# Expert phase: low-part split of the down weights moved to GpSimd for the smaller tile sizes, and the wait for the output scatter moved to the next tile

A Trainium2 kernel in raw Bass, reviewed for correctness before it was run.

## The reference

~~~python
import math
import jax, jax.numpy as jnp
from jax import lax
import numpy as np
D_MODEL = 1024
BATCH = 1
SEQ = 2048
DEPTH = 1
HEAD_DIM = 64
ATTN_GROUPS = ((128, 1), (512, 4), (2048, 16))
N_ATTN_GROUPS = len(ATTN_GROUPS)
HEADS_PER_GROUP = 8
N_ATTN_HEADS = N_ATTN_GROUPS * HEADS_PER_GROUP
ATTN_OUT_WIDTH = HEADS_PER_GROUP * HEAD_DIM
QKV_WIDTH = 3 * N_ATTN_HEADS * HEAD_DIM
BLOCK = 128
REL_BUCKETS = 32
REL_MAX_DIST = 2048
SSM_WIDTH = D_MODEL // 2
SSM_GROUP = 16
SSM_GROUPS = SSM_WIDTH // SSM_GROUP
SSM_STATE = 64
IN_WIDTH = QKV_WIDTH + SSM_WIDTH + 2 * D_MODEL
N_EXPERTS = 32
TOP_K = 4
D_FF = D_MODEL
SWIGLU_LIMIT = 7.0
SWIGLU_ALPHA = 1.702
EPS = 1e-6
kernel_name = "hybrid_dilated_attn_s5_moe_block"
def rms_norm(x, g):
    xf = x.astype(jnp.float32)
    y = xf * lax.rsqrt(jnp.mean(xf * xf, axis=-1, keepdims=True) + EPS) * g.astype(jnp.float32)
    return y.astype(x.dtype)
def head_rms_norm(t, g):
    tf = t.astype(jnp.float32)
    return tf * lax.rsqrt(jnp.mean(tf * tf, axis=-1, keepdims=True) + EPS) * g.astype(jnp.float32)[:, None, :]
def rel_bucket_np(dist):
    max_exact = REL_BUCKETS // 2
    d = np.maximum(dist, 1).astype(np.float32)
    large = max_exact + (np.log(d / max_exact) / math.log(REL_MAX_DIST / max_exact)
                         * (REL_BUCKETS - max_exact)).astype(np.int32)
    large = np.minimum(large, REL_BUCKETS - 1)
    return np.where(dist < max_exact, dist, large).astype(np.int32)
def dilated_window_attention(q, k, v, bias_table, window, dilation):
    b, s, h, dh = q.shape
    span = window // dilation
    L = s // dilation
    blk = min(BLOCK, L)
    nblk = -(-L // blk)
    Lp = nblk * blk
    def to_blocks(t):
        t = t.reshape(b, L, dilation, h, dh).transpose(0, 2, 1, 3, 4).reshape(b * dilation, L, h, dh)
        t = jnp.pad(t, ((0, 0), (0, Lp - L), (0, 0), (0, 0)))
        return t.reshape(b * dilation, nblk, blk, h, dh)
    def with_prev(t):
        prev = jnp.pad(t, ((0, 0), (1, 0), (0, 0), (0, 0), (0, 0)))[:, :-1]
        return jnp.concatenate([prev, t], axis=2)
    qb = to_blocks(q)
    kc = with_prev(to_blocks(k))
    vc = with_prev(to_blocks(v))
    qi = np.arange(blk)[:, None]
    ki = np.arange(2 * blk)[None, :]
    steps = qi + blk - ki
    band = (steps >= 0) & (steps <= span)
    key_pos = np.arange(nblk)[:, None] * blk - blk + np.arange(2 * blk)[None, :]
    mask = band[None] & (key_pos >= 0)[:, None, :]
    bucket = rel_bucket_np(np.clip(steps, 0, None) * dilation)
    bias = jnp.transpose(bias_table[bucket], (2, 0, 1)).astype(jnp.float32)
    logits = jnp.einsum('nbqhd,nbkhd->nbhqk', qb, kc) + bias
    logits = jnp.where(mask[None, :, None], logits, -jnp.inf)
    m = jnp.max(logits, axis=-1, keepdims=True)
    p = jnp.exp(logits - m)
    den = jnp.sum(p, axis=-1)
    o = jnp.einsum('nbhqk,nbkhd->nbqhd', p, vc) / jnp.transpose(den, (0, 1, 3, 2))[..., None]
    lse = jnp.transpose(m[..., 0] + jnp.log(den), (0, 1, 3, 2))
    o = o.reshape(b, dilation, Lp, h, dh)[:, :, :L].transpose(0, 2, 1, 3, 4).reshape(b, s, h, dh)
    lse = lse.reshape(b, dilation, Lp, h)[:, :, :L].transpose(0, 2, 1, 3).reshape(b, s, h)
    return o, lse
def s5_ssm(u, a_re, a_im, log_dt, b_re, b_im, c_re, c_im, d_skip):
    bsz, s, _ = u.shape
    uf = u.astype(jnp.float32).reshape(bsz, s, SSM_GROUPS, SSM_GROUP)
    lam = lax.complex(a_re.astype(jnp.float32), a_im.astype(jnp.float32))
    dt = jnp.exp(log_dt.astype(jnp.float32))[:, None]
    a_bar = jnp.exp(lam * dt)
    b_mat = lax.complex(b_re.astype(jnp.float32), b_im.astype(jnp.float32))
    b_bar = ((a_bar - 1.0) / lam)[..., None] * b_mat
    bu = jnp.einsum('bsgc,gnc->bsgn', uf.astype(jnp.complex64), b_bar)
    a_full = jnp.broadcast_to(a_bar, bu.shape)
    def combine(earlier, later):
        a1, b1 = earlier
        a2, b2 = later
        return a2 * a1, a2 * b1 + b2
    _, states = lax.associative_scan(combine, (a_full, bu), axis=1)
    c_mat = lax.complex(c_re.astype(jnp.float32), c_im.astype(jnp.float32))
    y = jnp.einsum('bsgn,gcn->bsgc', states, c_mat).real
    y = y + d_skip.astype(jnp.float32).reshape(SSM_GROUPS, SSM_GROUP) * uf
    return y.reshape(bsz, s, SSM_WIDTH).astype(u.dtype)
def moe_ffn(h, w_router, b_router, w_gu, b_gu, w_down, b_down):
    b, s, d = h.shape
    t = h.reshape(-1, d)
    logits = (t @ w_router + b_router).astype(jnp.float32)
    top_v, top_i = lax.top_k(logits, TOP_K)
    gates = jax.nn.softmax(top_v, axis=-1)
    flat_e = top_i.reshape(-1)
    order = jnp.argsort(flat_e)
    e_sorted = flat_e[order]
    tok = order // TOP_K
    xs = t[tok]
    sizes = jnp.bincount(flat_e, length=N_EXPERTS).astype(jnp.int32)
    gu = lax.ragged_dot(xs, w_gu, sizes) + b_gu[e_sorted]
    x_glu = jnp.minimum(gu[:, :D_FF], SWIGLU_LIMIT)
    x_lin = jnp.clip(gu[:, D_FF:], -SWIGLU_LIMIT, SWIGLU_LIMIT)
    act = x_glu * jax.nn.sigmoid(SWIGLU_ALPHA * x_glu) * (x_lin + 1.0)
    out = lax.ragged_dot(act, w_down, sizes) + b_down[e_sorted]
    out = out * gates.reshape(-1)[order][:, None].astype(out.dtype)
    y = jnp.zeros_like(t).at[tok].add(out)
    return y.reshape(b, s, d)
def setup_inputs(seed: int = 0) -> dict:
    key = jax.random.key(seed)
    ks = jax.random.split(key, 26)
    f32 = jnp.float32
    L = DEPTH
    nrm = lambda k, shape, scale: jax.random.normal(k, shape, f32) * scale
    n_idx = jnp.arange(SSM_STATE, dtype=f32)
    return {
        "x": nrm(ks[0], (BATCH, SEQ, D_MODEL), 1.0),
        "g_mix": 1.0 + nrm(ks[1], (L, D_MODEL), 0.02),
        "w_in": nrm(ks[2], (L, D_MODEL, IN_WIDTH), D_MODEL ** -0.5),
        "q_gain": 1.0 + nrm(ks[3], (L, N_ATTN_GROUPS, HEAD_DIM), 0.02),
        "k_gain": 1.0 + nrm(ks[4], (L, N_ATTN_GROUPS, HEAD_DIM), 0.02),
        "rel_bias": nrm(ks[5], (REL_BUCKETS, N_ATTN_HEADS), 0.5),
        "ssm_a_re": -0.5 + nrm(ks[6], (L, SSM_GROUPS, SSM_STATE), 0.01),
        "ssm_a_im": math.pi * n_idx + nrm(ks[7], (L, SSM_GROUPS, SSM_STATE), 0.01),
        "ssm_log_dt": jax.random.uniform(ks[8], (L, SSM_GROUPS), f32, math.log(1e-3), math.log(1e-1)),
        "ssm_b_re": nrm(ks[9], (L, SSM_GROUPS, SSM_STATE, SSM_GROUP), (2 * SSM_GROUP) ** -0.5),
        "ssm_b_im": nrm(ks[10], (L, SSM_GROUPS, SSM_STATE, SSM_GROUP), (2 * SSM_GROUP) ** -0.5),
        "ssm_c_re": nrm(ks[11], (L, SSM_GROUPS, SSM_GROUP, SSM_STATE), (2 * SSM_STATE) ** -0.5),
        "ssm_c_im": nrm(ks[12], (L, SSM_GROUPS, SSM_GROUP, SSM_STATE), (2 * SSM_STATE) ** -0.5),
        "ssm_d": nrm(ks[13], (L, SSM_WIDTH), 1.0),
        "w_glu": nrm(ks[14], (L, SSM_WIDTH, SSM_WIDTH), SSM_WIDTH ** -0.5),
        "b_glu": nrm(ks[15], (L, SSM_WIDTH), 0.01),
        "w_attn_proj": nrm(ks[16], (L, ATTN_OUT_WIDTH, D_MODEL), ATTN_OUT_WIDTH ** -0.5),
        "w_ssm_proj": nrm(ks[17], (L, SSM_WIDTH, D_MODEL), SSM_WIDTH ** -0.5),
        "w_out": nrm(ks[18], (L, D_MODEL, D_MODEL), D_MODEL ** -0.5),
        "g_ffn": 1.0 + nrm(ks[19], (L, D_MODEL), 0.02),
        "w_router": nrm(ks[20], (L, D_MODEL, N_EXPERTS), D_MODEL ** -0.5),
        "b_router": nrm(ks[21], (L, N_EXPERTS), 0.01),
        "w_gate_up": nrm(ks[22], (L, N_EXPERTS, D_MODEL, 2 * D_FF), D_MODEL ** -0.5),
        "b_gate_up": nrm(ks[23], (L, N_EXPERTS, 2 * D_FF), 0.01),
        "w_down": nrm(ks[24], (L, N_EXPERTS, D_FF, D_MODEL), D_FF ** -0.5),
        "b_down": nrm(ks[25], (L, N_EXPERTS, D_MODEL), 0.01),
    }
def reference(x, g_mix, w_in, q_gain, k_gain, rel_bias, ssm_a_re, ssm_a_im, ssm_log_dt,
              ssm_b_re, ssm_b_im, ssm_c_re, ssm_c_im, ssm_d, w_glu, b_glu, w_attn_proj,
              w_ssm_proj, w_out, g_ffn, w_router, b_router, w_gate_up, b_gate_up, w_down, b_down):
    b, s, _ = x.shape
    for l in range(DEPTH):
        h = rms_norm(x, g_mix[l])
        proj = h @ w_in[l]
        qkv = proj[..., :QKV_WIDTH].reshape(b, s, 3, N_ATTN_GROUPS, HEADS_PER_GROUP, HEAD_DIM)
        u = proj[..., QKV_WIDTH:QKV_WIDTH + SSM_WIDTH]
        gate_a = proj[..., QKV_WIDTH + SSM_WIDTH:QKV_WIDTH + SSM_WIDTH + D_MODEL]
        gate_b = proj[..., QKV_WIDTH + SSM_WIDTH + D_MODEL:]
        q = head_rms_norm(qkv[:, :, 0], q_gain[l]) * (HEAD_DIM ** -0.5)
        k = head_rms_norm(qkv[:, :, 1], k_gain[l])
        v = qkv[:, :, 2].astype(jnp.float32)
        outs, lses = [], []
        for gi, (window, dilation) in enumerate(ATTN_GROUPS):
            table = rel_bias[:, gi * HEADS_PER_GROUP:(gi + 1) * HEADS_PER_GROUP]
            o_g, lse_g = dilated_window_attention(q[:, :, gi], k[:, :, gi], v[:, :, gi], table, window, dilation)
            outs.append(o_g)
            lses.append(lse_g)
        w_den = jax.nn.softmax(jnp.stack(lses, axis=0), axis=0)
        attn = jnp.einsum('gbsh,gbshd->bshd', w_den, jnp.stack(outs, axis=0))
        y_a = attn.reshape(b, s, ATTN_OUT_WIDTH).astype(x.dtype) @ w_attn_proj[l]
        y_s = s5_ssm(u, ssm_a_re[l], ssm_a_im[l], ssm_log_dt[l], ssm_b_re[l], ssm_b_im[l],
                     ssm_c_re[l], ssm_c_im[l], ssm_d[l])
        y_s = jax.nn.gelu(y_s)
        y_s = y_s * jax.nn.sigmoid(y_s @ w_glu[l] + b_glu[l])
        y_b = y_s @ w_ssm_proj[l]
        mixed = jax.nn.sigmoid(gate_a) * y_a + jax.nn.sigmoid(gate_b) * y_b
        x = x + mixed @ w_out[l]
        h2 = rms_norm(x, g_ffn[l])
        x = x + moe_ffn(h2, w_router[l], b_router[l], w_gate_up[l], b_gate_up[l], w_down[l], b_down[l])
    return x
_drawn_inputs = setup_inputs
def setup_inputs(seed=0):
    import zlib
    import numpy as np
    out = dict(_drawn_inputs(seed))
    spreads = {}
    factors = {'g_mix': 2.929,
     'q_gain': 4.985,
     'k_gain': 5.45,
     'ssm_a_re': 200.0,
     'b_glu': 26.072,
     'b_gate_up': 8.0,
     'b_down': 22.792,
     'ssm_a_im': 21.805,
     'ssm_log_dt': 22.867,
     'ssm_b_re': 28.334,
     'ssm_b_im': 31.744,
     'ssm_c_re': 32.056,
     'ssm_c_im': 31.592,
     'b_router': 4.238}
    for name, (base, spread) in spreads.items():
        noise = np.random.default_rng([zlib.crc32(name.encode()), seed]).standard_normal(out[name].shape)
        drawn = base * np.exp(spread * noise) if base else spread * noise
        out[name] = __import__('jax').numpy.asarray(drawn.astype(out[name].dtype))
    for name, factor in factors.items():
        out[name] = (out[name] * factor).astype(out[name].dtype)
    return out
~~~

## The kernel before

This version passed the check below.

Parts that the change does not touch are left out, as marked.

~~~python
from contextlib import ExitStack
import numpy as np
import concourse.bass as bass
from concourse import mybir
ALU = mybir.AluOpType
ACT = mybir.ActivationFunctionType
AX = mybir.AxisListType
F32 = mybir.dt.float32
F32R = mybir.dt.float32r
I32 = mybir.dt.int32
U32 = mybir.dt.uint32
ds = bass.ds
P = 128
D = 1024
KD = D // P
S = 2048
NT = S // P
DH = 64
GROUPS = ((128, 1), (512, 4), (2048, 16))
HG = 8
AW = HG * DH
NFT = AW // P
QKV = 3 * len(GROUPS) * AW
EPS = 1e-6
CH = 512
NCH = S // CH
NBLK = CH // P
MASKED = 1e30
BUCKETS, MAX_DIST = 32, 2048
STEPS_W = 384
RW = DH + 2
SW = 512
SG, SC, SN = 32, 16, 64
PAIRS = SG // 2
TS = 16
NC = S // TS
NE = 32
TOPK = 4
FF = 1024
NF = FF // P
SIZES = (384, 336, 320, 304, 288, 272, 256, 240, 224, 208, 192, 176, 160)
LARGE, HALF = SIZES[0], 256
POOL_SPLIT = 0
NK = len(SIZES)
NGT = LARGE // P
REGION = -(-S // LARGE) * LARGE
SLOTS = NE * REGION + LARGE
DUMP = S + LARGE
TW = 3 + NK
TILES = 2 * NE + 2
LIMIT, ALPHA = 7.0, 1.702
class Tools:
    used = []
    def __init__(self, nc, ctx, tag):
        self.nc, self.ctx, self.tag, self.taken, self.cleared = nc, ctx, tag, [], []
        ctx.callback(self.give_back)
    def sb(self, name, shape, dt=F32):
        return self.ctx.enter_context(self.nc.sbuf_tensor(f"{self.tag}_{name}", list(shape), dt))
    def ps(self, name, shape=(P, 512), dt=F32):
        return self.ctx.enter_context(self.nc.psum_tensor(f"{self.tag}_{name}", list(shape), dt))
    def sem(self, name):
        self.taken.append(self.nc.alloc_semaphore(f"{self.tag}_{name}"))
        return self.taken[-1]
    def give_back(self):
        for sem in self.cleared:
            self.nc.release_semaphore(sem)
        Tools.used = Tools.used + self.taken
    def clear_used(self, pool):
        for sem in Tools.used:
            pool.sem_clear(sem)
        self.cleared, Tools.used = Tools.used, []
    def sems(self, names):
        return [self.sem(n) for n in names.split()]
class Steps:
    def __init__(self, eng, sem, base=0):
        self.eng, self.sem, self.base, self.n = eng, sem, base, 0
    def __call__(self, ins):
        self.n += 1
        ins.then_inc(self.sem, 1)
        self.eng.wait_ge(self.sem, self.base + self.n)
def stop_until(eng, sem, value, tick):
    eng.wait_ge(sem, value)
    eng.sem_inc(tick, 1)
def on_rows(row, n):
    return row.rearrange("(a w) -> a w", a=1).to_broadcast([n, row.shape[0]])
# ... lines 86 to 101 left out
def project(nc, x, g_row, w_in, ident, ssm, rel_bias, onehot, prm, rho, s5_d, rows_d, rep_d, u_d, qkv_d, gate_d,
            pads, fills):
    XR, RAW, RING, OR, OB = 3, 4, 9, 3, 6
    MAPS, TABLES, BIAS = 3, 6, 9
    HALVINGS = 10
    TWO_PI = 2 * np.pi
# ... lines 108 to 110 left out
    ROUND = 1.5 * 2.0 ** 23
    BP = 4
    NG = len(GROUPS)
    CONST, CONST_AT = 10, (3, 6, 9, 12)
    W, OM, KT = TS * SC, (TS + 1) * SC, TS * SC // P
    a_re, a_im, log_dt, b_re, b_im, c_re, c_im, d_skip = ssm
    tab_d, cpad_d, inT_d, first_d = s5_d
    U, V, Q, GATE = "u", "v", "q", "gate"
# ... lines 119 to 122 left out
    NM = len(mats)
    NS = NM * KD
    with ExitStack() as ctx:
# ... lines 126 to 193 left out
        with nc.Block() as block:
# ... lines 195 to 492 left out
            def _(dve):
# ... lines 494 to 511 left out
                def low(b):
                    for h in range(2):
                        part = (slice(None), slice(4 * h, 4 * h + 4), slice(b * P, (b + 1) * P))
                        dve.wait_ge(hh_ready, 2 * b + h + 1)
                        tt(hl[part], pt[h][:, :].rearrange("p (k n) -> p k n", k=4), hh[part].bitcast(F32),
                           ALU.subtract).then_inc(hl_ready, 1)
                def split(s):
                    dve.wait_ge(wh_ready, s + 1)
                    tt(wl[:, s % RING, :], landed(s)[0][:, :], wh[:, s % RING, :].bitcast(F32), ALU.subtract).then_inc(
                        wl_ready, 1)
                def leave(n):
# ... lines 523 to 705 left out
def s5(nc, u_d, ident, rho, s5_d, y_out, loads):
    tab_d, cpad_d, inT_d, first_d = s5_d
    BP = 4
    NB = PAIRS // BP
    W = TS * SC
    KT = W // P
    JT = TS // KT
    with ExitStack() as ctx:
# ... lines 714 to 739 left out
        with nc.Block() as block:
            @block.sync
            def _(sp):
# ... lines 743 to 767 left out
                def store(b):
                    sp.wait_ge(o_saved, 4 * (b + 1))
                    sp.dma_start(y_out[:, b, :], yT[b % 2][:, :]).then_inc(y_stored[b % 2], 16)
                load_tok(0)
                load_maps(0)
# ... lines 773 to 985 left out
def attention(nc, qkv_d, gains, rep_d, ident, pieces, spare, early, rows0, y_src, att_d):
    NB, PR = 6, 3
    AO = 4
# ... lines 989 to 991 left out
    NBL = len(blocks)
    PB = HG // 2
    NU = NBL * PB
    with ExitStack() as ctx:
# ... lines 996 to 1023 left out
        with nc.Block() as block:
# ... lines 1025 to 1057 left out
            def _(pool):
# ... lines 1059 to 1061 left out
                for n in range(NBL):
# ... lines 1063 to 1067 left out
                    if n % 2 and n // 2 < len(pieces):
# ... lines 1069 to 1072 left out
                        pool.wait_ge(high, r + 1)
                        pool.tensor_tensor(l, raw[r % PR][:, :], h.bitcast(F32), ALU.subtract).then_inc(low, 1)
            @block.tensor
            def _(pe):
# ... lines 1077 to 1209 left out
def mix(nc, ident, yT_d, att_d, gate_d, weights, b_glu, w_out, spare, early, rows0, x_rows, mixed_d):
    KA = AW // P
    NO = D // P
    NG = len(GROUPS)
    COMBINE_AT, TURN_AT, SPLIT_AT = ((2, 3, 4, 5), (0, 1, 3, 4)), ((3, 4, 5, 6), (1, 3, 4, 5)), (1, 0)
    GLU_AT = {2: (0, 1), 4: (2, 3)}
    GATED_AT, LOAD_AT = (3, 5), ((2, 3, 4, 5), (1, 2, 4, 5))
    GR, MR, OB = 3, 3, 4
    with ExitStack() as ctx:
# ... lines 1219 to 1245 left out
        with nc.Block() as block:
# ... lines 1247 to 1429 left out
            def _(dve):
                tt = dve.tensor_tensor
                def split_y(c):
                    for k in range(KA):
                        dve.wait_ge(yh_ready, KA * c + k + 1)
                        tt(yl[c % 2][:, k, :], y[:, k, :], yh[c % 2][:, k, :].bitcast(F32), ALU.subtract).then_inc(yl_ready, 1)
                def gate(c, f):
                    dve.wait_ge(sig, KA * c + f + 1)
                    tt(y[:, f, :], y[:, f, :], sg[f % 2][:, :], ALU.mult).then_inc(gated, 1)
                def split_gated(c):
                    for k in range(KA):
                        dve.wait_ge(y2h_ready, KA * c + k + 1)
                        tt(yl[c % 2][:, k, :], y[:, k, :], yh[c % 2][:, k, :].bitcast(F32), ALU.subtract).then_inc(
                            y2l_ready, 1)
                chain = Steps(dve, step)
# ... lines 1445 to 1475 left out
                def save(n):
                    part_ = (slice(None), slice(None), slice(n % NBLK * P, (n % NBLK + 1) * P))
                    z = n // NBLK % 2
                    dve.wait_ge(ah_ready, n + 1)
                    tt(al[z][part_], pt[n % 2][:, :, :], ah[z][part_].bitcast(F32), ALU.subtract).then_inc(al_ready, 1)
                def weighed(t):
                    r = t % GR
# ... lines 1483 to 1539 left out
def route(nc, x, mixed_d, w, early, g_row, w_router, b_router, ident, upper, ones, acc_d, h2_d, slots_d,
          table_d):
    with ExitStack() as ctx:
# ... lines 1543 to 1583 left out
        with nc.Block() as block:
# ... lines 1585 to 1600 left out
            def _(act):
# ... lines 1602 to 1622 left out
                def split(t, i, z, first=False):
# ... lines 1624 to 1627 left out
                    act.activation(mh[z][:, :], mt[z][:, :], ACT.Copy).then_inc(mh_ready, 1)
                def tile(i, z, more):
                    t = 2 * i + z
                    normalise(t + 1, 1 - z)
# ... lines 1632 to 1739 left out
            def _(dve):
# ... lines 1741 to 1745 left out
                FRONT, PER = 2, 13
# ... lines 1747 to 1763 left out
                def split(t, z):
                    dve.wait_ge(mh_ready, t + 1)
                    tt(ml[z][:, :], mt[z][:, :], mh[z][:, :].bitcast(F32), ALU.subtract).then_inc(ml_ready, 1)
                def choose(t, z, chain, more=False):
                    dve.wait_ge(lg_mm, t + 2)
# ... lines 1769 to 1793 left out
                    if more:
                        split(t + 3, 1 - z)
                def tile(i, z, more):
                    t = 2 * i + z
                    chain = Steps(dve, step, FRONT + PER * t)
# ... lines 1799 to 1801 left out
                for k in range(KD):
                    dve.wait_ge(wh_ready, k + 1)
                    tt(wl[:, k, :], w[:, k, :], wh[:, k, :], ALU.subtract).then_inc(wl_ready, 1)
                    if k in (0, KD - 1):
                        split(k // (KD - 1), k // (KD - 1))
# ... lines 1807 to 1828 left out
                chain(tsc(two[:, :], rest[:, :], float(LARGE), None, ALU.is_gt))
                chain(stt(over[:, :], rest[:, :], -float(HALF), two[:, :], ALU.add, ALU.mult))
                chain(tt(rest[:, :], rest[:, :], over[:, :], ALU.subtract))
                tt(above[:, :, :], by_class(rest), limits, ALU.is_gt)
                chain(tt(before[:, :, :], by_class(over), limits, ALU.is_gt))
                chain(tt(above[:, :, :], above[:, :, :], before[:, :, :], ALU.add))
                tt(both[:, 0, :], above[:, 0, :], full[:, :], ALU.add)
                chain(tt(both[:, 1:, :], above[:, 1:, :], above[:, 0:NK - 1, :], ALU.subtract))
                chain(dve.tensor_tensor_scan(flat(upto), junk[:, 0:NK * NE], flat(both), 0.0, ALU.mult, ALU.add))
                tt(end[:, :], upto[:, :, NE - 1], ecol[:, 0:NK], ALU.subtract)
                chain(tsc(flat(before), flat(upto), row[:, :], None, ALU.is_le))
                chain(dve.tensor_reduce(ei[:, :], flat(before), AX.X, ALU.add))
                chain(tt(flat(before), flat(before), flat(upto), ALU.mult))
                chain(dve.tensor_reduce(nth[:, :], flat(before), AX.X, ALU.max))
                tt(nth[:, :], row[:, :], nth[:, :], ALU.subtract)
                chain(tsc(above[:, 0, 0:NK - 1], ecol[:, 1:NK], float(NE), ei[:, :], ALU.mult, ALU.is_le))
                chain(dve.tensor_reduce(kind[:, :], above[:, 0, 0:NK - 1], AX.X, ALU.add))
                tsc(later[:, :], kind[:, :], 1.0, None, ALU.is_ge)
                tsc(whole[:, :], kind[:, :], float(SIZES.index(HALF)), None, ALU.is_equal)
                chain(stt(own[:, :], kind[:, :], -float(NE), ei[:, :], ALU.mult, ALU.add))
                tsc(full[:, :], full[:, :], later[:, :], float(LARGE), ALU.mult, ALU.mult)
# ... lines 1850 to 1852 left out
                chain(tt(pair[:, :], pair[:, :], whole[:, :], ALU.mult))
                chain(stt(at[:, :], nth[:, :], 1.0, pair[:, :], ALU.subtract, ALU.mult))
                tsc(tab_i[:, TW - 1:TW].bitcast(F32), at[:, :], float(LARGE - HALF), float(LARGE), ALU.mult, ALU.add)
                chain(tt(whole[:, :], later[:, :], whole[:, :], ALU.subtract))
                tsc(two[:, :], two[:, :], whole[:, :], float(HALF), ALU.mult, ALU.mult)
                chain(tsc(later[:, :], later[:, :], float(HALF - LARGE), float(LARGE), ALU.mult, ALU.add))
                chain(tt(full[:, :], full[:, :], two[:, :], ALU.add))
                tt(nth[:, :], nth[:, :], later[:, :], ALU.mult)
# ... lines 1861 to 1869 left out
def experts(nc, ident, w_gu, b_gu, w_down, b_down, h2_d, acc_d, slots_d, table_d):
    RAW = 4
    G3 = LARGE // P
    B6 = 2 * G3
    with ExitStack() as ctx:
        t_ = Tools(nc, ctx, "ex")
        tab = t_.sb("tab", [1, TILES * TW], I32)
        wg = [t_.sb(f"wg{r}", [P, KD, 2, P]) for r in range(RAW)]
        wd = [t_.sb(f"wd{r}", [P, D]) for r in range(RAW)]
        wgh, wgl = ([t_.sb(f"{n}{z}", [P, KD, 2, P], F32R) for z in range(2)] for n in ("wgh", "wgl"))
        wdh, wdl = ([t_.sb(f"{n}{z}", [P, D], F32R) for z in range(2)] for n in ("wdh", "wdl"))
        nxt, cur = (t_.sb(n, [P, G3, 2], I32) for n in ("nxt", "cur"))
        lim = t_.sb("lim", [P, 1], I32)
        pos, inside = (t_.sb(n, [P, G3]) for n in ("pos", "inside"))
        xg = t_.sb("xg", [P, G3, D])
        xs = t_.sb("x", [P, 2, KD, LARGE], F32R)
        xh, xl = xs[:, 0, :, :], xs[:, 1, :, :]
# ... lines 1887 to 1889 left out
        ath, atl = ([t_.sb(f"{n}{z}", [P, LARGE], F32R) for z in range(2)] for n in ("ath", "atl"))
        part = [t_.sb(f"part{j}", [P, HALF]) for j in range(2)]
        y = t_.sb("y", [P, G3, D])
        down = [t_.ps(f"d{n}") for n in range(B6)]
        gu = [t_.ps(f"g{j}") for j in range(2)]
        wg_in = [t_.sem(f"wg_in{r}") for r in range(RAW)]
        wd_in = [t_.sem(f"wd_in{r}") for r in range(RAW)]
        (tab_in, sl0_in, b_in, bd_in, wgh_ready, wgl_ready, wdh_ready, wdl_ready, gu_mm, down_mm, gu_read, act_ready, clip, sig,
         part_ready, summed, lower, prod, at_step, turned, xh_ready, xl_ready, sl_in, g_in, cur_ready, b_ready, y_ready, y_scaled, y_out,
         y_free, pos_ready, lim_in, inside_ready) = t_.sems(
            "tab_in sl0_in b_in bd_in wgh_ready wgl_ready wdh_ready wdl_ready gu_mm down_mm gu_read act_ready clip sig "
            "part_ready summed lower prod at_step turned xh_ready xl_ready sl_in g_in cur_ready b_ready y_ready y_scaled y_out "
            "y_free pos_ready lim_in inside_ready")
        tick = t_.sem("tick")
        def numbers(eng):
            eng.wait_ge(tab_in, 16)
# ... lines 1906 to 1912 left out
        def stacked(g, size):
            return size - g * P <= P // 2
        def on_pool(size):
            return size <= POOL_SPLIT
        with nc.Block() as block:
            @block.sync
            def _(sp):
                def expert(i):
                    return sp.value_load(tab[0:1, ds(i * TW, 1)], min_val=0, max_val=NE - 1)
                def weights(e, f):
                    r = f % RAW
                    sp.dma_start(wg[r][:, :, :, :], w_gu[ds(e, 1), f].rearrange("o p k j n -> (o p) k j n")).then_inc(
                        wg_in[r], 16)
                    sp.dma_start(wd[r][:, :], w_down[ds(e, 1), f * P:(f + 1) * P, :].rearrange("o p n -> (o p) n")).then_inc(
                        wd_in[r], 16)
                def biases(e):
                    sp.dma_start(bin_[:, :], b_gu[ds(e, 1)].rearrange("o p n -> (o p) n")).then_inc(b_in, 16)
                sp.dma_start(tab[:, :], table_d.rearrange("a b -> (a b)").rearrange("(o n) -> o n", o=1)).then_inc(tab_in, 16)
                sp.wait_ge(tab_in, 16)
                base = sp.value_load(tab[0:1, 1:2], min_val=0, max_val=NE * REGION)
                sp.dma_start(nxt[:, :, :], slots_d[ds(base, LARGE), :].rearrange("(g p) w -> p g w", p=P)).then_inc(sl0_in, 16)
                e = expert(0)
                weights(e, 0)
                biases(e)
                n = numbers(sp)[-1]
                sp.wait_ge(g_in, 16 * G3)
                for f in range(1, RAW):
                    weights(e, f)
                with sp.Fori(0, n) as i:
                    e = expert(i)
                    for f in range(NF - RAW):
                        sp.wait_ge(wgl_ready, NF * i + f + 1)
                        sp.wait_ge(wdl_ready, NF * i + f + 1)
                        weights(e, f + RAW)
                    sp.wait_ge(y_ready, B6 * i + B6)
                    sp.dma_start(bd[:, :], b_down[ds(e, 1), :].to_broadcast([P, D])).then_inc(bd_in, 16)
                    e = expert(i + 1)
                    sp.wait_ge(b_ready, i + 1)
                    biases(e)
                    for f in range(RAW):
                        sp.wait_ge(wgl_ready, NF * i + NF - RAW + f + 1)
                        sp.wait_ge(wdl_ready, NF * i + NF - RAW + f + 1)
                        weights(e, f)
                for r in range(RAW):
                    sp.wait_ge(wg_in[r], n * (16 * NF // RAW) + 16)
                    sp.wait_ge(wd_in[r], n * (16 * NF // RAW) + 16)
                stop_until(sp, b_in, n * 16 + 16, tick)
            @block.gpsimd
            def _(pool):
                pool.sem_inc(y_free, 1)
                pool.iota(pos[:, :], [[P, G3]], base=0, channel_multiplier=1,
                          allow_small_or_imprecise_dtypes=True).then_inc(pos_ready, 1)
                def limit(i):
                    pool.dma_start(lim[:, :], table_d[ds(i, 1), TW - 1:TW].to_broadcast([P, 1])).then_inc(lim_in, 16)
                def fetch(i, ng, first=False):
                    if first:
                        pool.wait_ge(sl0_in, 16)
                    else:
                        base = pool.value_load(tab[0:1, ds(i * TW + 1, 1)], min_val=0, max_val=NE * REGION)
                        pool.dma_start(nxt[:, :, :], slots_d[ds(base, LARGE), :].rearrange("(g p) w -> p g w", p=P)).then_inc(
                            sl_in, 16)
                        limit(i)
                        stop_until(pool, sl_in, 16 * i, tick)
                        stop_until(pool, turned, B6 * i, tick)
                    for g in range(ng):
                        pool.indirect_dma_start(
                            out=xg[:, g, :], out_offset=None, in_=h2_d,
                            in_offset=bass.IndirectOffsetOnAxis(ap=nxt[:, g, 0:1].bitcast(U32), axis=0)).then_inc(
                                g_in, 16 if g < ng - 1 else 16 * (1 + G3 - ng))
                def tile(i, ng):
                    stop_until(pool, g_in, 16 * G3 * i + 16 * G3, tick)
                    stop_until(pool, lim_in, 16 * i + 16, tick)
                    pool.tensor_copy(cur[:, :, 0], nxt[:, :, 0])
                    pool.tensor_scalar(inside[:, :], pos[:, :], lim[:, :].bitcast(F32), None, ALU.is_lt).then_inc(inside_ready, 1)
                    stop_until(pool, inside_ready, i + 1, tick)
                    pool.tensor_tensor(cur[:, :, 1].bitcast(F32), nxt[:, :, 1].bitcast(F32), inside[:, :],
                                       ALU.mult).then_inc(cur_ready, 1)
                    stop_until(pool, cur_ready, i + 1, tick)
                    fetch(i + 1, ng)
                    for g in range(ng):
                        stop_until(pool, y_scaled, G3 * i + g + 1, tick)
                        pool.indirect_dma_start(
                            out=acc_d, out_offset=bass.IndirectOffsetOnAxis(ap=cur[:, g, 0:1].bitcast(U32), axis=0),
                            in_=y[:, g, :], in_offset=None, compute_op=ALU.add).then_inc(
                                y_out, 16 if g < ng - 1 else 16 * (1 + G3 - ng))
                    pool.wait_ge(y_out, 16 * G3 * i + 16 * G3)
                    pool.sem_inc(y_free, 1)
                pool.wait_ge(pos_ready, 1)
                fetch(0, G3, True)
                limit(0)
                ends = numbers(pool)
                t_.clear_used(pool)
                for k, size in enumerate(SIZES):
                    with pool.Fori(ends[k - 1] if k else 0, ends[k]) as i:
                        tile(i, -(-size // P))
                pool.wait_ge(g_in, ends[-1] * (16 * G3) + 16 * G3)
                pool.wait_ge(lim_in, ends[-1] * 16 + 16)
            @block.tensor
            def _(pe):
                pe.sem_inc(down_mm, 1)
                ends = numbers(pe)
                def turn(i, b, nb):
                    g, h = divmod(b, 2)
                    if b >= 2:
                        pe.wait_ge(xl_ready, B6 * i + b - 1)
                    for k in range(4):
                        last = pe.transpose(gu[b % 2][:, k * P:(k + 1) * P],
                                            xg[:, g, (4 * h + k) * P:(4 * h + k + 1) * P], ident[:, :])
                    last.then_inc(turned, counts_for(b, nb))
                def gate_up(i, f, size):
                    pe.wait_ge(wgl_ready, NF * i + f + 1)
                    if f == 0:
                        pe.wait_ge(xl_ready, B6 * i + B6)
                    h, l = wgh[f % 2], wgl[f % 2]
                    for j in range(2):
                        if f:
                            pe.wait_ge((clip, gu_read)[j], NF * i + f)
                        for k in range(KD):
                            if two_halves(size):
                                pe.matmul(gu[j][:, 0:2 * size].rearrange("p (r n) -> p r n", r=2), h[:, k, j, :],
                                          xs[:, :, k, 0:size], start=(k == 0), stop=False)
                            else:
                                for x in (xh, xl):
                                    pe.matmul(gu[j][:, 0:size], h[:, k, j, :], x[:, k, 0:size],
                                              start=(k == 0 and x is xh), stop=False)
                            last = pe.matmul(gu[j][:, 0:size], l[:, k, j, :], xh[:, k, 0:size], start=False,
                                             stop=(k == KD - 1))
                        last.then_inc(gu_mm, 1)
                def down_product(i, f, g, ng, size):
                    if g == 0:
                        pe.wait_ge(wdl_ready, NF * i + f + 1)
                        pe.wait_ge(act_ready, 2 * NF * i + 2 * f + 2)
                        if f == 0:
                            pe.wait_ge(y_ready, B6 * i + B6)
                    z = f % 2
                    for h in range(2):
                        if stacked(g, size):
                            for m, w in ((P, wdh), (P // 2, wdl)) if f == 0 else ((P // 2, wdl), (P, wdh)):
                                last = pe.matmul(down[2 * g + h][0:m, :], ath[z][:, g * P:g * P + m],
                                                 w[z][:, h * 512:(h + 1) * 512], start=(f == 0 and m == P),
                                                 stop=(f == NF - 1 and m == P))
                            continue
                        for a, w in ((ath, wdh), (ath, wdl), (atl, wdh)):
                            last = pe.matmul(down[2 * g + h][:, :], a[z][:, g * P:(g + 1) * P],
                                             w[z][:, h * 512:(h + 1) * 512], start=(f == 0 and a is ath and w is wdh),
                                             stop=(f == NF - 1 and a is atl))
                    if g == ng - 1:
                        last.then_inc(down_mm, 1)
                def tile(i, size):
                    ng = -(-size // P)
                    gate_up(i, 0, size)
                    for f in range(1, NF):
                        gate_up(i, f, size)
                        for g in range(ng):
                            down_product(i, f - 1, g, ng, size)
                    pe.wait_ge(g_in, 16 * G3 * i + 32 * G3)
                    pe.wait_ge(gu_read, NF * i + NF)
                    for g in range(ng):
                        turn(i + 1, 2 * g, 2 * ng)
                        turn(i + 1, 2 * g + 1, 2 * ng)
                        down_product(i, NF - 1, g, ng, size)
                pe.wait_ge(g_in, 16 * G3)
                for b in range(B6):
                    turn(0, b, B6)
                for k, size in enumerate(SIZES):
                    with pe.Fori(ends[k - 1] if k else 0, ends[k]) as i:
                        tile(i, size)
            @block.scalar
            def _(act):
                ends = numbers(act)
                def split_gate_up(i, f, free=None):
                    if free is not None:
                        act.wait_ge(gu_mm, free)
                    act.wait_ge(wg_in[f % RAW], 16 * (NF // RAW) * i + 16 * (f // RAW) + 16)
                    act.activation(flat(wgh[f % 2][:, :, :, :]), flat(wg[f % RAW][:, :, :, :]), ACT.Copy).then_inc(
                        wgh_ready, 1)
                def split_down(i, f, free=None):
                    if free is not None:
                        act.wait_ge(down_mm, free)
                    act.wait_ge(wd_in[f % RAW], 16 * (NF // RAW) * i + 16 * (f // RAW) + 16)
                    act.activation(wdh[f % 2][:, :], wd[f % RAW][:, :], ACT.Copy).then_inc(wdh_ready, 1)
                def save_x(i, nb):
                    for b in range(nb):
                        g, h = divmod(b, 2)
                        act.wait_ge(turned, B6 * i + b + 1)
                        act.activation(xh[:, 4 * h:4 * h + 4, g * P:(g + 1) * P],
                                       gu[b % 2][:, :].rearrange("p (k n) -> p k n", k=4),
                                       ACT.Copy).then_inc(xh_ready, counts_for(b, nb))
                def scale(i, ng):
                    act.wait_ge(cur_ready, i + 1)
                    for g in range(ng):
                        act.wait_ge(y_ready, B6 * i + B6 + (2 * g + 2 if g < ng - 1 else B6))
                        act.activation(y[:, g, :], y[:, g, :], ACT.Copy, scale=cur[:, g, 1:2].bitcast(F32)).then_inc(
                            y_scaled, 1 if g < ng - 1 else 1 + G3 - ng)
                def tile(i, size):
                    def upper_half(f, j):
                        if two_halves(size):
# ... lines 2110 to 2112 left out
                        else:
                            act.sem_inc(part_ready, 1)
                    act.wait_ge(b_ready, i + 1)
                    for f in range(NF):
# ... lines 2117 to 2124 left out
                        di, nf = divmod(f + 1, NF)
                        split_down(i + di, nf, NF * i + f + 1)
                    scale(i, -(-size // P))
                split_gate_up(0, 0)
                save_x(0, B6)
                split_down(0, 0)
                split_gate_up(0, 1)
                for k, size in enumerate(SIZES):
                    with act.Fori(ends[k - 1] if k else 0, ends[k]) as i:
                        tile(i, size)
            @block.vector
            def _(dve):
                tt, tsc, stt = dve.tensor_tensor, dve.tensor_scalar, dve.scalar_tensor_tensor
                dve.sem_inc(y_ready, B6)
                ends = numbers(dve)
                def split_gate_up(s, z, r):
                    dve.wait_ge(wgh_ready, s + 1)
                    tt(flat(wgl[z][:, :, :, :]), flat(wg[r][:, :, :, :]), flat(wgh[z][:, :, :, :]).bitcast(F32),
                       ALU.subtract).then_inc(wgl_ready, 1)
                def split_down(s, z, r):
                    dve.wait_ge(wdh_ready, s + 1)
                    tt(wdl[z][:, :], wd[r][:, :], wdh[z][:, :].bitcast(F32), ALU.subtract).then_inc(wdl_ready, 1)
                def save_x(i, nb):
                    for b in range(nb):
                        g, h = divmod(b, 2)
                        part = (slice(None), slice(4 * h, 4 * h + 4), slice(g * P, (g + 1) * P))
                        dve.wait_ge(xh_ready, B6 * i + b + 1)
                        tt(xl[part], gu[b % 2][:, :].rearrange("p (k n) -> p k n", k=4), xh[part].bitcast(F32),
                           ALU.subtract).then_inc(xl_ready, counts_for(b, nb))
                def tile(i, size):
                    nb = 2 * -(-size // P)
                    w, tail = slice(0, size), (nb // 2 - 1) * P
                    chain = Steps(dve, at_step, 2 * NF * i)
                    def add_clip(f, j, t, bound, done):
                        bias = bgu[:, NF * j + f:NF * j + f + 1]
                        dve.wait_ge(gu_mm, 2 * NF * i + 2 * f + j + 1)
                        if two_halves(size):
                            dve.wait_ge(part_ready, 2 * NF * i + 2 * f + j + 1)
                            tt(t, gu[j][:, w], part[j][:, w], ALU.add).then_inc(summed, 1)
                            dve.wait_ge(summed, 2 * NF * i + 2 * f + j + 1)
                            tsc(t, t, bound, None, ALU.min).then_inc(done, 1)
                        else:
                            dve.sem_inc(summed, 1)
                            tsc(t, gu[j][:, w], bias, bound, ALU.add, ALU.min).then_inc(done, 1)
                    dve.wait_ge(b_in, 16 * i + 16)
                    dve.tensor_copy(bgu[:, 0:NF], bin_[:, 0:NF])
                    tsc(bgu[:, NF:], bin_[:, NF:], 1.0, None, ALU.add).then_inc(b_ready, 1)
                    dve.wait_ge(b_ready, i + 1)
                    for f in range(NF):
                        z = f % 2
                        add_clip(f, 0, t1[z][:, w], LIMIT, clip)
                        if two_halves(size):
                            dve.wait_ge(sig, NF * i + f + 1)
                            tt(t4[z][:, w], t1[z][:, w], sg[z][:, w], ALU.mult).then_inc(prod, 1)
                        add_clip(f, 1, t2[z][:, w], LIMIT + 1.0, gu_read)
                        if f == 0 and not on_pool(size):
                            split_down(NF * i, 0, 0)
                        if two_halves(size):
                            dve.wait_ge(gu_read, NF * i + f + 1)
                        else:
                            dve.wait_ge(sig, NF * i + f + 1)
                            tt(t4[z][:, w], t1[z][:, w], sg[z][:, w], ALU.mult).then_inc(prod, 1)
                        dve.wait_ge(prod, NF * i + f + 1)
                        chain(stt(at[z][:, w], t2[z][:, w], 1.0 - LIMIT, t4[z][:, w], ALU.max, ALU.mult))
                        if f:
                            dve.wait_ge(down_mm, NF * i + f)
                        chain(dve.tensor_copy(ath[z][:, w], at[z][:, w]))
                        if stacked(nb // 2 - 1, size):
                            for a, b, t, c in ((0, tail, atl, 0), (tail, size, ath, P // 2)):
                                tt(t[z][:, a + c:b + c], at[z][:, a:b], ath[z][:, a:b].bitcast(F32),
                                   ALU.subtract).then_inc(act_ready, 1)
                        else:
                            tt(atl[z][:, w], at[z][:, w], ath[z][:, w].bitcast(F32), ALU.subtract).then_inc(act_ready, 2)
                        if f == NF - 1:
                            save_x(i + 1, nb)
                            add_bias(i, nb, size)
                        split_gate_up(NF * i + f + 2, z, (f + 2) % RAW)
                        if f < NF - 1 and not on_pool(size):
                            split_down(NF * i + f + 1, 1 - z, (f + 1) % RAW)
                def add_bias(i, nb, size):
                    dve.wait_ge(bd_in, 16 * i + 16)
                    dve.wait_ge(y_free, i + 1)
                    dve.wait_ge(down_mm, NF * i + NF + 1)
                    for b in range(nb):
                        g, h = divmod(b, 2)
                        cols = slice(h * 512, (h + 1) * 512)
                        if stacked(g, size):
                            tt(y[0:P // 2, g, cols], down[b][0:P // 2, :], bd[0:P // 2, cols], ALU.add).then_inc(lower, 1)
                        else:
                            tt(y[:, g, cols], down[b][:, :], bd[:, cols], ALU.add).then_inc(y_ready, counts_for(b, nb))
                    if stacked(nb // 2 - 1, size):
                        for b in range(nb - 2, nb):
                            g, h = divmod(b, 2)
                            cols = slice(h * 512, (h + 1) * 512)
                            dve.wait_ge(lower, 2 * i + h + 1)
                            tt(y[0:P // 2, g, cols], down[b][P // 2:P, :], y[0:P // 2, g, cols],
                               ALU.add).then_inc(y_ready, counts_for(b, nb))
                    else:
                        dve.sem_inc(lower, 2)
                split_gate_up(0, 0, 0)
                save_x(0, B6)
                split_gate_up(1, 1, 1)
                for k, size in enumerate(SIZES):
                    with dve.Fori(ends[k - 1] if k else 0, ends[k]) as i:
                        tile(i, size)
def hybrid_layer(nc, a, acc_d):
    Tools.used = []
    scratch = lambda name, shape, dt=F32: nc.dram_tensor(name, list(shape), dt, kind="Internal").ap()
# ... lines 2233 to 2245 left out
    with ExitStack() as outer:
# ... lines 2247 to 2249 left out
        with ExitStack() as over:
# ... lines 2251 to 2266 left out
            with ExitStack() as ctx:
                KA = AW // P
# ... lines 2269 to 2290 left out
def kernel(x, g_mix, w_in, q_gain, k_gain, rel_bias, ssm_a_re, ssm_a_im, ssm_log_dt, ssm_b_re, ssm_b_im, ssm_c_re,
# ... lines 2292 to 2318 left out
    a = {k: nc.dram_tensor(f"in_{k}", v.shape, mybir.dt.from_np(v.dtype), kind="ExternalInput").ap()
         for k, v in arrays.items()}
    out = nc.dram_tensor("out", [DUMP, D], F32, kind="ExternalOutput").ap()
# ... lines 2322 to 2325 left out
~~~

## The change

For tiles of at most 256 rows, the Vector engine is relieved of the fp32r low-part subtraction for seven of the eight down-weight slices, and the otherwise lightly loaded GpSimd engine does it. Slice 0 stays on the Vector engine, and both engines count their results on the one semaphore `wdl_ready`. GpSimd no longer waits for its scatter at the end of a tile. It first makes slice 1 of the next tile, then waits for the scatter and frees `y`, so the scatter overlaps useful work.

~~~diff
--- before.py
+++ after.py
@@ -39,9 +39,9 @@
 FF = 1024
 NF = FF // P
 SIZES = (384, 336, 320, 304, 288, 272, 256, 240, 224, 208, 192, 176, 160)
 LARGE, HALF = SIZES[0], 256
-POOL_SPLIT = 0
+POOL_SPLIT = HALF
 NK = len(SIZES)
 NGT = LARGE // P
 REGION = -(-S // LARGE) * LARGE
 SLOTS = NE * REGION + LARGE
@@ -1958,9 +1958,8 @@
                     sp.wait_ge(wd_in[r], n * (16 * NF // RAW) + 16)
                 stop_until(sp, b_in, n * 16 + 16, tick)
             @block.gpsimd
             def _(pool):
-                pool.sem_inc(y_free, 1)
                 pool.iota(pos[:, :], [[P, G3]], base=0, channel_multiplier=1,
                           allow_small_or_imprecise_dtypes=True).then_inc(pos_ready, 1)
                 def limit(i):
                     pool.dma_start(lim[:, :], table_d[ds(i, 1), TW - 1:TW].to_broadcast([P, 1])).then_inc(lim_in, 16)
@@ -1978,9 +1977,19 @@
                         pool.indirect_dma_start(
                             out=xg[:, g, :], out_offset=None, in_=h2_d,
                             in_offset=bass.IndirectOffsetOnAxis(ap=nxt[:, g, 0:1].bitcast(U32), axis=0)).then_inc(
                                 g_in, 16 if g < ng - 1 else 16 * (1 + G3 - ng))
-                def tile(i, ng):
+                def split_down(s, z, r):
+                    stop_until(pool, wdh_ready, s + 1, tick)
+                    stop_until(pool, wdl_ready, s, tick)
+                    pool.tensor_tensor(wdl[z][:, :], wd[r][:, :], wdh[z][:, :].bitcast(F32),
+                                       ALU.subtract).then_inc(wdl_ready, 1)
+                def tile(i, size):
+                    ng = -(-size // P)
+                    if on_pool(size):
+                        split_down(NF * i + 1, 1, 1)
+                    pool.wait_ge(y_out, 16 * G3 * i)
+                    pool.sem_inc(y_free, 1)
                     stop_until(pool, g_in, 16 * G3 * i + 16 * G3, tick)
                     stop_until(pool, lim_in, 16 * i + 16, tick)
                     pool.tensor_copy(cur[:, :, 0], nxt[:, :, 0])
                     pool.tensor_scalar(inside[:, :], pos[:, :], lim[:, :].bitcast(F32), None, ALU.is_lt).then_inc(inside_ready, 1)
@@ -1988,24 +1997,26 @@
                     pool.tensor_tensor(cur[:, :, 1].bitcast(F32), nxt[:, :, 1].bitcast(F32), inside[:, :],
                                        ALU.mult).then_inc(cur_ready, 1)
                     stop_until(pool, cur_ready, i + 1, tick)
                     fetch(i + 1, ng)
+                    if on_pool(size):
+                        for f in range(2, NF):
+                            split_down(NF * i + f, f % 2, f % RAW)
                     for g in range(ng):
                         stop_until(pool, y_scaled, G3 * i + g + 1, tick)
                         pool.indirect_dma_start(
                             out=acc_d, out_offset=bass.IndirectOffsetOnAxis(ap=cur[:, g, 0:1].bitcast(U32), axis=0),
                             in_=y[:, g, :], in_offset=None, compute_op=ALU.add).then_inc(
                                 y_out, 16 if g < ng - 1 else 16 * (1 + G3 - ng))
-                    pool.wait_ge(y_out, 16 * G3 * i + 16 * G3)
-                    pool.sem_inc(y_free, 1)
                 pool.wait_ge(pos_ready, 1)
                 fetch(0, G3, True)
                 limit(0)
                 ends = numbers(pool)
                 t_.clear_used(pool)
                 for k, size in enumerate(SIZES):
                     with pool.Fori(ends[k - 1] if k else 0, ends[k]) as i:
-                        tile(i, -(-size // P))
+                        tile(i, size)
+                pool.wait_ge(y_out, ends[-1] * (16 * G3))
                 pool.wait_ge(g_in, ends[-1] * (16 * G3) + 16 * G3)
                 pool.wait_ge(lim_in, ends[-1] * 16 + 16)
             @block.tensor
             def _(pe):
@@ -2176,9 +2187,9 @@
                         if two_halves(size):
                             dve.wait_ge(sig, NF * i + f + 1)
                             tt(t4[z][:, w], t1[z][:, w], sg[z][:, w], ALU.mult).then_inc(prod, 1)
                         add_clip(f, 1, t2[z][:, w], LIMIT + 1.0, gu_read)
-                        if f == 0 and not on_pool(size):
+                        if f == 0:
                             split_down(NF * i, 0, 0)
                         if two_halves(size):
                             dve.wait_ge(gu_read, NF * i + f + 1)
                         else:
~~~

## The check

The check is the build for the chip, then a run in the instruction-level simulator with its race detector on. The run must end, and the outputs must be finite and agree with the reference within bounds. The ways it can end:

A. it passes
B. a data race: two accesses to the same memory (SBUF, PSUM or DRAM) that nothing orders, a PSUM bank conflict among them
C. a semaphore race: a wait that different increments can meet, or an increment or clear that is not ordered with a wait and can change what the wait sees
D. deadlock or hang: instructions wait on each other for ever, whether the build finds the cycle, the simulator stops, or the run times out
E. NaN or inf turns up in an output or on the way
F. wrong values: finite, but they differ from the reference by more than the check allows
G. a read of memory that was never written or still holds another tile's data, or an access out of bounds
H. the build refuses the kernel: no space, an operand or instruction that the hardware rules do not allow, or a check of the builder such as low-precision accumulation
I. the chip stops the program with an error

## The review, before the run

**1. `wdl_ready` now has two producers.** This is the riskiest part. In an on-pool tile i, Vector makes slice 0 and GpSimd makes slices 1 to 7, so there are still eight increments per tile.
- GpSimd waits with `stop_until(pool, wdl_ready, s, tick)` before raising the count to s+1. Its increments therefore follow Vector's slice 0 and each other.
- Vector does not wait on `wdl_ready`, so its slice 0 of tile i must be ordered after GpSimd's slice 7 of tile i-1. It runs after `add_clip(f, 1, ...)`, which waits for `gu_mm` at 16i+2.
- PE issues `gate_up(i, 0)` only after `down_product(i-1, 7)`, which waits for `wdl_ready` at 8i. That chain closes the gap.
- Sizes descend, so the single switch is from Vector-only tiles to shared ones. GpSimd's first wait there is 8i+1, which is Vector's slice 0.

**2. `wdl[z]`, `wdh[z]` and `wd[r]`.**
- ACT writes `wdh` for slice s after waiting for `down_mm` at s. PE starts that semaphore at 1, so product s-2, the last reader of both `wdh[z]` and `wdl[z]`, is finished.
- GpSimd waits for `wdh_ready` at s+1 and inherits this order, as Vector did before. It also inherits ACT's `wd_in` wait.
- SP reloads `wd[r]` after `wdl_ready` reaches that slice's count, so GpSimd's read is over.
- ACT overwrites `wdh[z]` only after product s, and that product needs GpSimd's result.
- Indices agree: slice 1 uses `(1, 1)` and the rest use `f % 2, f % RAW`. NF=8 is a multiple of both 2 and RAW=4.

**3. `y_free`, `y_out` and `y`.**
- The initial increment is gone, but tile i waits for `y_out` at 48i and raises `y_free` to i+1. That is the count `add_bias(i)` wants. For i=0 the wait is for 0.
- Each tile adds exactly 48 to `y_out` through `16 * (1 + G3 - ng)`.
- The wait stands before tile i's scatter, so accumulates into `acc_d` from two tiles do not overlap.
- The last tile is covered by the new `pool.wait_ge(y_out, ends[-1] * (16 * G3))`.

**4. `cur`.** The previous scatter takes its offsets from `cur`. The `y_out` wait comes before `tensor_copy(cur[:, :, 0], ...)`, and ACT's reads end before `y_scaled`. This is safe.

**5. Deadlock.**
- GpSimd's slice 1 needs Vector's slice 0 and ACT's slice 1. The latter needs `down_mm` at 8i+1, meaning the whole previous tile; neither needs tile i's `y_free`.
- GpSimd then waits for the old scatter, `g_in`, `lim_in`, `sl_in` and `turned` at 6(i+1). All come from work already issued or from tile i-1.
- The gathers for i+1 are issued before slice 2, so PE's late wait for `g_in` at 48i+96 can be met.
- Slices 2 to 7 need ACT's slice f, which needs product f-2. Product f in turn waits for GpSimd's slice f. There is no cycle.
- `y_scaled` is awaited only after slice 7 is made, so product 7 and `add_bias` can finish.
- SP's extra dependence on GpSimd's counts delays loads but closes no loop.

**6. Operands and numerics.** The operation, operand views and output buffer match Vector's version. `attention` already has GpSimd compute `pool.tensor_tensor(l, raw[...], h.bitcast(F32), ALU.subtract)`. All operands are in SBUF, so the Trainium skill's rule in "PSUM — Partial Sum Buffer" that GpSimd cannot touch PSUM is respected. Each partition is independent, so no GpSimd core reads another's output.

**7. Port sharing.** Vector and GpSimd may block each other on the shared SBUF port pair. This costs time, not correctness.

**8. `tick`.** It gains 14 increments per on-pool tile, under 1,000 over at most 66 tiles. Nothing waits on it.

The place that deserves least trust is the ordering of Vector's slice-0 increment behind GpSimd's slice 7, because it runs indirectly through PE and `gu_mm`.

Chances: A 88%, B 3%, C 4%, D 2%, E 0.5%, F 1%, G 0.5%, H 0.8%, I 0.2%.

Forecast: A.

## The result

The version passed the check. It also gave the right result on a Trainium2 chip.

## An earlier try

An earlier version of this change failed with a semaphore race:

~~~text
SemaphoreRace: Pool (I-22747) increments semaphore 151:ex_wdl_ready from 113 to 114 and is not ordered after SP (I-37304)'s wait for it >= 113, which can be met by DVE (I-35258) (incremented it to 113) and also by this update: on hardware the wait may pass after either.
~~~

From that version to this one:

~~~diff
--- before.py
+++ after.py
@@ -1974,18 +1974,19 @@
                         stop_until(pool, sl_in, 16 * i, tick)
                         stop_until(pool, turned, B6 * i, tick)
                     for g in range(ng):
                         pool.indirect_dma_start(
                             out=xg[:, g, :], out_offset=None, in_=h2_d,
                             in_offset=bass.IndirectOffsetOnAxis(ap=nxt[:, g, 0:1].bitcast(U32), axis=0)).then_inc(
                                 g_in, 16 if g < ng - 1 else 16 * (1 + G3 - ng))
                 def split_down(s, z, r):
                     stop_until(pool, wdh_ready, s + 1, tick)
+                    stop_until(pool, wdl_ready, s, tick)
                     pool.tensor_tensor(wdl[z][:, :], wd[r][:, :], wdh[z][:, :].bitcast(F32),
                                        ALU.subtract).then_inc(wdl_ready, 1)
                 def tile(i, size):
                     ng = -(-size // P)
                     if on_pool(size):
                         split_down(NF * i + 1, 1, 1)
                     pool.wait_ge(y_out, 16 * G3 * i)
                     pool.sem_inc(y_free, 1)
                     stop_until(pool, g_in, 16 * G3 * i + 16 * G3, tick)
~~~

## Which parts matter

Each of these was run through the same check:

- the change without its part at lines 1962 to 1962 (from `pool.sem_inc(y_free, 1)`) of the kernel before: passed the check
- the change without its part at lines 1982 to 1982 (from `def tile(i, ng):`) of the kernel before: was refused by the build ("IndexError: index 3 for dimension 1 is out of range [0, 3) for [128, 3, 1024]. Note bass does not support negative indexing. /   line 1960, in experts: @block.gpsimd /   line 2007, in _: tile(i, size)")
- the change without its part at lines 1998 to 1999 (from `pool.wait_ge(y_out, 16 * G3 * i + 16 * G3)`) of the kernel before: passed the check

## Why

The kernel holds because the two producers of `wdl_ready` always take turns in one fixed order, and because the later scatter wait still stands before every reuse of `y`, `cur` and `acc_d`.

**GpSimd behind Vector.** In an on-pool tile, Vector brings the count to 8i+1 and GpSimd to 8i+2 through 8i+8. The line that fixes the order is `stop_until(pool, wdl_ready, s, tick)`.

The earlier try lacked it and failed. The tool names a GpSimd increment "from 113 to 114" and SP's wait for ">= 113". Since 113 = 8·14+1, this is SP's wait for f=0 in trip 14, and the GpSimd work is `split_down(NF * i + 1, 1, 1)` with s=113. In that version `split_down` waited only for `wdh_ready`, and the tool found nothing that put its increment after Vector's slice 0.

GpSimd could therefore have supplied count 113 itself. SP would then have reloaded `wd[0]` through `weights(e, f + RAW)` while Vector could still be reading it. PE is less exposed: it also waits for `act_ready`, which Vector raises after slice 0 in its own order. With the added line, only Vector can make count 113.

**Vector behind GpSimd.** Vector does not wait on `wdl_ready` before slice 0 of the next tile. It has passed `dve.wait_ge(down_mm, NF * i + NF + 1)` in the previous tile's `add_bias`. `down_mm` starts at 1, so this count means that product 7 of that tile is done, and PE starts that product only after `pe.wait_ge(wdl_ready, NF * i + f + 1)` with f=7. The `gu_mm` wait in `add_clip` gives the same order again.

**The weight buffers.** Slice s of `wdh` is made after `down_mm` reaches s, so product s-2 has finished with both `wdh[z]` and `wdl[z]`. GpSimd inherits this through `wdh_ready`. SP reloads `wd[r]` only after the count for that slice. A wrong ring index would break this; not run.

**`y`, `cur` and `acc_d`.** `pool.wait_ge(y_out, 16 * G3 * i)` stands before `cur` is rewritten and before tile i's accumulating scatter. The final wait covers the last tile.

**`y_free` is not the only guard of `y`.** Two runs with a part left out decide this.
- Keeping the initial `pool.sem_inc(y_free, 1)` puts `y_free` one ahead, and it passed.
- Keeping the old wait and increment at the tile's end raises `y_free` twice per tile, and it passed. That run also kept the stricter `y_out` wait.

The code gives a reason. `add_bias(i)` also waits for product 7. PE issues that product after `pe.wait_ge(g_in, 16 * G3 * i + 32 * G3)`. Those gathers come from `fetch(i + 1, ng)`, which GpSimd reaches only after its `y_out` wait of tile i. The earlier scatter is thus finished before `y` is rewritten, whatever `y_free` says.

**The refused run** kept `def tile(i, ng)` while the call passed `size`, so `ng` became 384 and index 3 fell outside `[128, 3, 1024]`. It shows that the parts belong together and says nothing of ordering.

**Not settled.** A version without any `y_free`, without the `y_out` waits, or with the `wdl_ready` wait on slice 1 only was not run. For slices 2 to 7 that wait looks back at GpSimd's own increment, so the earlier failure does not show that it is needed there. No timing is shown.

## On a chip

The result on a Trainium2 chip was right, so correctness is not left to the simulator alone. The speed is open: the Trainium skill's "SBUF — State Buffer" page says that a Vector instruction with two SBUF inputs and a GpSimd instruction that reads SBUF hold each other off on the shared port pair, and no timing is shown. No chip run of the earlier try is shown.

## The review in hindsight

The forecast of A was right. The deciding step was the first section: it named `wdl_ready` as having two producers, asked for the order in both directions, and found `stop_until(pool, wdl_ready, s, tick)` for one and the path through PE for the other. The earlier try shows that this was the right place to look, since the version without that line failed there with a semaphore race.

The review gave least trust to Vector's slice 0 behind GpSimd's slice 7. The earlier failure was in the opposite direction, which this version closes with an explicit wait. A shorter proof for the distrusted direction was available: Vector's own `down_mm` wait in the previous `add_bias`.

One small gap: the section on `y_free` checked that the count is the one `add_bias(i)` wants and did not ask whether anything else orders `y`. The `g_in` wait on PE does, and the two passing runs with loose `y_free` counts agree.

## What to carry to other kernels

When work moves to a second engine that raises the same semaphore, show for every count which engine can produce it, and check the handover in both directions. A wait on the input's semaphore need not order the new producer behind the old one; the earlier try failed exactly there, and a wait on the shared semaphore itself cured it. When a guard semaphore's counts change, look for a second path that already gives the order: here looser `y_free` counts also passed.
